# A change to a kernel

A Trainium2 kernel in Tile. Each change is traced through the code before it is run; then its result is given, and at the end why.

## The inputs

From the reference program:

~~~python
D_MODEL = 1024
BATCH = 1
SEQ = 512
DEPTH = 1
DEC_BATCH = 1
DEC_SEQ = 64
PAST_LEN = 1024
CHUNK = 64
EPS = 1e-6
D_FF = 4096
SSD_HEADS = 16
SSD_HEAD_DIM = 64
SSD_WIDTH = SSD_HEADS * SSD_HEAD_DIM
SSD_GROUPS = 4
SSD_STATE = 128
SSD_CONV = 4
SSD_CONV_DIM = SSD_WIDTH + 2 * SSD_GROUPS * SSD_STATE
ATT_HEADS = 8
ATT_HEAD_DIM = 64
ATT_WIDTH = ATT_HEADS * ATT_HEAD_DIM
ATT_LEFT_CHUNKS = 8
ATT_PAST = ATT_LEFT_CHUNKS * CHUNK
REL_CLIP = 128
MLSTM_HEADS = 4
MLSTM_HEAD_DIM = 128
MLSTM_WIDTH = MLSTM_HEADS * MLSTM_HEAD_DIM
IN_SIZES = (SSD_WIDTH, SSD_CONV_DIM, SSD_HEADS,
            ATT_WIDTH, ATT_WIDTH, ATT_WIDTH,
            MLSTM_WIDTH, MLSTM_WIDTH, MLSTM_WIDTH, MLSTM_WIDTH, MLSTM_HEADS, MLSTM_HEADS,
            3 * D_MODEL)
IN_DIM = sum(IN_SIZES)
kernel_name = "hybrid_streaming_ssd_band_mlstm_step"
~~~

The reference program's inputs, by name, type and shape:

~~~text
x_prompt: float32 [1, 512, 1024]
x_sample: float32 [1, 64, 1024]
cache_attn_k: float32 [1, 1, 512, 8, 64]
cache_attn_v: float32 [1, 1, 512, 8, 64]
state_ssd: float32 [1, 1, 16, 64, 128]
state_ssd_conv: float32 [1, 1, 3, 2048]
state_mlstm_c: float32 [1, 1, 4, 128, 128]
state_mlstm_n: float32 [1, 1, 4, 128]
state_mlstm_m: float32 [1, 1, 4]
norm_ffn1: float32 [1, 1024]
w_ffn1_in: float32 [1, 1024, 8192]
w_ffn1_out: float32 [1, 4096, 1024]
norm_mix: float32 [1, 1024]
w_in: float32 [1, 1024, 9752]
ssd_conv_w: float32 [1, 4, 2048]
ssd_conv_b: float32 [1, 2048]
ssd_dt_bias: float32 [1, 16]
ssd_a_log: float32 [1, 16]
ssd_d: float32 [1, 16]
ssd_norm: float32 [1, 1024]
attn_rel_bias: float32 [1, 257, 8]
mlstm_gate_bias: float32 [1, 8]
mlstm_norm: float32 [1, 512]
w_proj_ssd: float32 [1, 1024, 1024]
w_proj_attn: float32 [1, 512, 1024]
w_proj_mlstm: float32 [1, 512, 1024]
w_out: float32 [1, 1024, 1024]
norm_ffn2: float32 [1, 1024]
w_ffn2_in: float32 [1, 1024, 8192]
w_ffn2_out: float32 [1, 4096, 1024]
final_norm: float32 [1024]
~~~

## The kernel

This version passes the check below. Parts that the changes do not touch are left out, as marked.

~~~python
from collections import deque
from contextlib import ExitStack, contextmanager, nullcontext
from functools import partial
import numpy as np
import concourse.bass as bass
import concourse.tile as tile
from concourse import mybir
from concourse.masks import make_identity
F32 = mybir.dt.float32
F32R = mybir.dt.float32r
AF = mybir.ActivationFunctionType
ALU = mybir.AluOpType
AX = mybir.AxisListType
T = 576
TP = 512
HALVES = ((0, 256), (256, 320))
CH = [(0, 128), (128, 128), (256, 128), (384, 128), (512, 64)]
NB = 63
NS = 115
FH = 288
NPLAIN = 4
BUFS = {"g": 9, "t": 5, "P": 4, "Q": 2, "bias": 2}
FBUFS = {"P": 5, "g": 5, "s": 3}
WBUFS = {"wr": 5, "wx": 4, "wy": 2, "ph": 6, "pl": 6}
PBUFS = {"s": 2, "x": 2, "v": 1}
NWARM = 14
AHEAD = 5
EVAC = 300
NGATES = {10: 0, 11: 4}
STAY = (8, 9, 10, 11)
ORDER = [(c[0], int(c[1])) for c in "a0 a1 m0 s0 a2 a3 s1 m1 s2 m2 s3 m3".split()]
TC = {"schedule_with_timeline_sim": True}
C_G1, C_GM, C_GS, C_G2, C_GF = 0, 8, 16, 24, 32
C_D = 40
C_CW = 48
C_CB = 112
C_ML = 128
C_GB = 132
C_AL = 183
C_M0 = 134
C_CS = 135
C_N = 203
O_Z, O_X, O_B, O_C, O_DT = 0, 1024, 2048, 2560, 3072
O_AQ, O_AK, O_AV = 3088, 3600, 4112
O_MQ, O_MK, O_MV, O_MO, O_MI, O_MF = 4624, 5136, 5648, 6160, 6672, 6676
O_GS, O_GA, O_GM = 6680, 7704, 8728
class Rows(list):
    def __getitem__(self, at):
        p, k, t = at
        return super().__getitem__(k)[p, t]
class Hybrid:
    def __init__(self, ctx, tc, I, O):
        self.tc, self.nc, self.I, self.O = tc, tc.nc, I, O
        self.op = None
        self.stay = {}
        self.plan = []
        self.splan = []
        self.ahead = {}
        self.between = None
        self.b_i = 0
        self.behind = 0
        self.jobs, self.gap, self.side = deque(), 0, iter(())
        nc = self.nc
        self.const = ctx.enter_context(tc.tile_pool(name="const", bufs=1))
        self.dram = ctx.enter_context(tc.tile_pool(name="scr", bufs=1, space=bass.MemoryType.DRAM))
        c = self.const
        self.R1 = c.tile([128, 8, T], F32, name="R1")
        self.rs = c.tile([128, T], F32, name="rs")
        self.small = ctx.enter_context(tc.tile_pool(name="small", bufs=8, reuse_waits="tile"))
        self.wt = ctx.enter_context(tc.tile_pool(name="wt", bufs=1, reuse_waits="tile"))
        self.xs = self.dram.tile([128, 8, T], F32, name="xs")
        self.ys = [self.dram.tile([128, T], F32, name=f"ys{i}") for i in range(16)]
        self.gs = [self.dram.tile([128, T], F32, name=f"gs{i}") for i in range(24)]
        self.scr = self.dram.tile([24, T], F32, name="scr_rows")
    @contextmanager
    def pools(self, name, **which):
        with ExitStack() as s:
            for n, kw in which.items():
                kw = kw or {}
                setattr(self, n, s.enter_context(self.tc.tile_pool(name=name + n, bufs=1, reuse_waits="tile", **kw)))
            yield
    PS = dict(space=bass.MemoryType.PSUM)
    def operand_tiles(self, pool):
        TG, ops = {}, {}
        for group in ((self.T_X1,), (self.T_X4,), (self.T_X3, self.T_A11), (self.T_A22,), (self.T_A21, self.T_X2)):
            n = len(group)
            hl = [pool.tile([128, n, 4, FH], F32R, name=f"T{p}{n}{group[0]}") for p in "HL"]
            TG[group[0]] = hl
            for i, t in enumerate(group):
                ops[t] = [v[:, i, :, :] for v in hl]
        return TG, ops
    def pair_of(self, pool, shape, names):
        return [pool.tile(shape, F32R, name=n) for n in names]
    @contextmanager
    def ffn_phase(self, name):
        with self.wide(name), self.pools(name, tp=None, wp=None):
            self.mixer = False
            self.TG, self.T = self.operand_tiles(self.tp)
            self.hidden = ExitStack()
            self.hidden_tiles(name)
            yield
            self.hidden.close()
    @contextmanager
    def wide(self, name):
        with self.pools(name, acc=self.PS, psp=self.PS):
            self.pbufs = {"x": 2}
            self.banks, self.bank_i = 6, 0
            yield
    def hidden_tiles(self, name):
        self.hidden.close()
        self.hidden.enter_context(self.pools(name, yp=dict(side="right"), qp=dict(side="right")))
        self.sqp = self.qp, {"na": 1, "sq": 2}
        self.YH, self.YL = self.pair_of(self.yp, [128, 8, T], ("YH", "YL"))
    def t(self, tag, shape=(128, T)):
        pool = self.gp if tag == "g" else self.fp
        return pool.tile(list(shape), F32, name=tag, tag=tag, bufs=BUFS[tag])
    def P(self, shape=(128, T)):
        pool, bufs = (self.fp, BUFS["P"]) if self.mixer else (self.wp, FBUFS["P"])
        return pool.tile(list(shape), F32, name="P", tag="P", bufs=bufs)
    def Q(self, shape=(128, 5, 128)):
        return self.fp.tile(list(shape), F32, name="Q", tag="Q", bufs=BUFS["Q"])
    def unit(self, shape, tag, bufs):
        return self.fp.tile(list(shape), F32, name=tag, tag=tag, bufs=bufs)
    def b(self, step, r0):
        i = 2 + self.b_i % 2 * 3
        self.b_i += 1
        self.nc.scalar.dma_start(self.R1[:, i:i + 2, :], self.rows(r0, 128, step))
        return [self.R1[:, i + j, :] for j in range(3)]
    def bank(self):
        i = self.bank_i % self.banks
        self.bank_i += 1
        return self.acc.tile([128, 512], F32, name="acc", tag=f"acc{i}", bufs=1)
    def half_bank(self, i):
        return self.acc.tile([128, 512], F32, name="acc", tag=f"acc{i}", bufs=1)[:, :FH]
    def ps(self, tag):
        return self.psp.tile([128, 512], F32, name="ps_" + tag, tag=tag, bufs=self.pbufs[tag])
    def squares(self, tag):
        pool, bufs = self.sqp
        if pool is self.op:
            return self.op.tile([128, T], F32, name=bufs[tag], tag=bufs[tag], bufs=2)[:, :320]
        return pool.tile([128, 320], F32, name=tag, tag=tag, bufs=bufs[tag])
    def sm(self):
        return self.small.tile([128, 8], F32, name="sm", tag="sm")
    def setup(self):
        nc, c = self.nc, self.const
        self.cst = c.tile([128, C_N], F32, name="cst")
        self.ones = c.tile([128, 128], F32, name="ones")
        nc.gpsimd.memset(self.ones, 1.0)
        self.mhalf = c.tile([128, 1], F32, name="mhalf")
        nc.gpsimd.memset(self.mhalf, -0.5)
        nc.gpsimd.tensor_tensor(self.sm()[:, 0:2], self.ones[:, 0:2], self.mhalf.broadcast_to([128, 2]), op=ALU.pow)
        warm = self.ps("x")
        for _ in range(NWARM):
            nc.tensor.matmul(warm[:, :128], self.ones, self.ones, start=True, stop=True)
        self.ident = c.tile([128, 128], F32, name="ident")
        make_identity(nc, self.ident)
        self.mask = c.tile([128, 128], F32, name="mask")
        nc.gpsimd.affine_select(out=self.mask, in_=self.ones, compare_op=ALU.is_ge, fill=0.0,
                                base=0, pattern=[[1, 128]], channel_multiplier=-1)
        self.zero = c.tile([128, 3], F32, name="zero")
        nc.gpsimd.memset(self.zero, 0.0)
    def weights(self, desc):
        if desc in self.ahead:
            return self.ahead.pop(desc)
        i = len(self.plan)
        self.plan.append(desc)
        return [self.weight_half(i, c) for c in (0, 512)]
    def weight_half(self, i, c):
        w = self.ring("wr")
        self.wload = self.nc.sync.dma_start(w, self.I["wblk"][i][:, c:c + 512]).ins
        return self.parts(w)
    def ring(self, tag, dt=F32, shape=(128, 512)):
        pool = self.gp if tag == "wy" else self.wt
        return pool.tile(list(shape), dt, name=tag, tag=tag, bufs=WBUFS[tag])
    def parts(self, src):
        return self.split(src, self.ring("ph", F32R), self.ring("pl", F32R))
    def col(self, name, n0):
        return (name, 0, 1024, n0, 128), [(0, 128, 8)]
    def matmuls(self, ps, h, parts, c0, step, nk, xh, xl, k0, ks=None):
        nc = self.nc
        a, n = HALVES[h]
        for k in ks or range(nk):
            o = k * step + c0
            hi, lo = parts[o // 512]
            wsl = slice(o % 512, o % 512 + 128)
            for i, (wt, xx) in enumerate(((hi, xh), (hi, xl), (lo, xh))):
                last = nc.tensor.matmul(ps[:, :n], wt[:, wsl], xx[:, k0 + k, a:a + n],
                                        start=(k == 0 and i == 0), stop=(k == nk - 1 and i == 2))
        return last.ins
    def gemm(self, tiles, xh, xl, k0=0, half_major=False, order=(0, 1), between=None):
        if half_major:
            wt = {}
            for h in order:
                if h == order[0] and between:
                    a, n = HALVES[h]
                    made = []
                    for desc, outs in tiles:
                        wt[desc] = self.weights(desc)
                        made.append((wt[desc], self.bank(), outs[0][1]))
                    for group in (made[:2], made[2:]):
                        for k in range(8):
                            for parts, ps, _ in group:
                                last = self.matmuls(ps, h, parts, 0, 128, 8, xh, xl, k0, (k,))
                    with self.tc.issue_after(last):
                        between()
                    for _, ps, evac in made:
                        evac(h, ps[:, :n], slice(a, a + n))
                    continue
                for desc, outs in tiles:
                    if desc not in wt:
                        wt[desc] = self.weights(desc)
                    for c0, evac in outs:
                        a, n = HALVES[h]
                        ps = self.bank()
                        self.matmuls(ps, h, wt[desc], c0, desc[4], desc[2] // 128, xh, xl, k0)
                        evac(h, ps[:, :n], slice(a, a + n))
            return
        for desc, outs in tiles:
            wt = self.weights(desc)
            for c0, evac in outs:
                for h in range(2):
                    a, n = HALVES[h]
                    ps = self.bank()
                    self.matmuls(ps, h, wt, c0, desc[4], desc[2] // 128, xh, xl, k0)
                    evac(h, ps[:, :n], slice(a, a + n))
    def split(self, src, hi, lo):
        self.cast = self.nc.scalar.copy(hi, src).ins
        self.nc.vector.tensor_tensor(lo, src, hi.bitcast(F32), op=ALU.subtract)
        return hi, lo
    def sumsq(self, x, k, h, acc, first=None):
        nc = self.nc
        a, n = HALVES[h]
        if first is True or first is None and k == 0:
            nc.scalar.activation(acc[:, :n], x[:, k, a:a + n], AF.Square)
            return
        sq = self.squares("sq")
        nc.scalar.activation(sq[:, :n], x[:, k, a:a + n], AF.Square)
        nc.vector.tensor_tensor(acc[:, :n], acc[:, :n], sq[:, :n], op=ALU.add)
    def rsqrt(self, r, src, m, scale, eps=1e-6):
        nc = self.nc
        first = nc.vector.tensor_scalar(r[:, :m], src, scale, eps, op0=ALU.mult, op1=ALU.add)
        second = nc.gpsimd.tensor_tensor(r[:, :m], r[:, :m], self.mhalf.broadcast_to([128, m]), op=ALU.pow)
        return first.ins, second.ins
    def total(self, sqs, n, pt):
        for c in range((n + 127) // 128):
            L = min(128, n - c * 128)
            for i, sq in enumerate(sqs):
                last = self.nc.tensor.matmul(pt[:L, c:c + 1], sq[:, c * 128:c * 128 + L], self.ones[:, 0:1],
                                             start=(i == 0), stop=(i == len(sqs) - 1))
        return last.ins
    def spread(self, pt, n):
        nc = self.nc
        r = self.sm()
        m = n // 128
        first = self.rsqrt(r, pt[:, :m], m, 1.0 / 1024)
        if n % 128:
            nc.vector.tensor_scalar(r[:64, m:m + 1], pt[:64, m:m + 1], 1.0 / 1024, 1e-6, op0=ALU.mult, op1=ALU.add)
            nc.gpsimd.tensor_tensor(r[:64, m:m + 1], r[:64, m:m + 1], self.mhalf[:64], op=ALU.pow)
        ps = self.ps("x")
        self.turned_out(ps, r, n)
        return ps, first
    def turned_out(self, ps, r, n):
        for c in range((n + 127) // 128):
            L = min(128, n - c * 128)
            self.nc.tensor.matmul(ps[:, c * 128:c * 128 + L], r[:L, c:c + 1].broadcast_to([L, 128]),
                                  self.ident[:L, :L], start=True, stop=True)
    def scaled(self, x, g0, hi, lo, k, sl, tile=False):
        nc = self.nc
        g = self.cst[:, g0 + k:g0 + k + 1]
        x = x if tile else x[:, k, sl]
        first = nc.scalar.activation(hi[:, k, sl], x, AF.Copy, scale=g)
        nc.vector.scalar_tensor_tensor(lo[:, k, sl], x, g, hi[:, k, sl].bitcast(F32),
                                       op0=ALU.mult, op1=ALU.subtract)
        return first.ins
    def norm(self, x, g0, hi, lo):
        nc = self.nc
        with self.tc.high_priority(offset=1500):
            for h, (a, n) in enumerate(HALVES):
                sl = slice(a, a + n)
                acc = self.squares("na")
                for k in range(8):
                    self.scaled(x, g0, hi, lo, k, sl)
                    self.sumsq(x, k, h, acc)
                pt = self.ps("x")
                self.total([acc], n, pt)
                nc.scalar.copy(self.rs[:, sl], self.spread(pt, n)[0][:, :n])
    def norm_first(self, x, g0, hi, lo):
        nc, tc = self.nc, self.tc
        cut = [slice(a, a + n) for a, n in HALVES]
        def behind(*which):
            order = ExitStack()
            for i in which:
                order.enter_context(tc.issue_after(i))
            return order
        def squared(h):
            n = HALVES[h][1]
            acc = self.s0.tile([128, 320], F32, name="na0", tag="na0", bufs=2)[:, :n]
            for k in range(8):
                sq = self.s0.tile([128, 320], F32, name="sq0", tag="sq0", bufs=3)[:, :n] if k else acc
                nc.scalar.activation(sq, x[:, k, cut[h]], AF.Square)
                if k:
                    nc.vector.tensor_tensor(acc, acc, sq, op=ALU.add)
            return acc
        def finish():
            pt, r = self.ps("x"), self.sm()
            with tc.high_priority(offset=1500):
                for h, at in ((0, 0), (1, 2)):
                    self.total([acc[h]], HALVES[h][1], pt[:, at:])
                self.rsqrt(r, pt[:, :4], 4, 1.0 / 1024)
                nc.vector.tensor_scalar(r[:64, 4:5], pt[:64, 4:5], 1.0 / 1024, 1e-6, op0=ALU.mult, op1=ALU.add)
                nc.gpsimd.tensor_tensor(r[:64, 4:5], r[:64, 4:5], self.mhalf[:64], op=ALU.pow)
                for h, at in ((0, 0), (1, 2)):
                    ps = self.ps("x")
                    self.turned_out(ps, r[:, at:], HALVES[h][1])
                    nc.scalar.copy(self.rs[:, cut[h]], ps[:, :HALVES[h][1]])
        with behind(self.cast_first[0]):
            for k in range(8):
                scaled = self.scaled(x, g0, hi, lo, k, cut[0])
        with behind(scaled, self.cast_first[1]):
            acc = [squared(0)]
        for k in range(8):
            scaled = self.scaled(x, g0, hi, lo, k, cut[1])
        with behind(scaled):
            acc.append(squared(1))
        yield
        finish()
    def norm_out(self, x, g0, out):
        nc = self.nc
        with self.tc.high_priority(offset=1500):
            for h in (1, 0):
                a, n = HALVES[h]
                sl = slice(a, a + n)
                acc = self.squares("na")
                pt = self.ps("x")
                for k in range(8):
                    if h == 0 and k == 7:
                        sq = self.squares("sq")
                        nc.scalar.activation(sq[:, :n], x[:, k, sl], AF.Square)
                        self.total([acc, sq], n, pt)
                    else:
                        self.sumsq(x, k, h, acc)
                    nc.scalar.activation(x[:, k, sl], x[:, k, sl], AF.Copy, scale=self.cst[:, g0 + k:g0 + k + 1])
                if h:
                    self.total([acc], n, pt)
                    ps, _ = self.spread(pt, n)
                    rb = self.rs[:, :320]
                    nc.scalar.copy(rb, ps[:, :n])
                else:
                    r = self.sm()
                    self.rsqrt(r, pt[:, :2], 2, 1.0 / 1024)
        tr = [self.bank() for _ in range(4)]
        for k in range(8):
            for c in range(2):
                nc.tensor.transpose(tr[2 * c + k // 4][:, (k % 4) * 128:(k % 4 + 1) * 128],
                                    x[:, k, c * 128:(c + 1) * 128], self.ident)
        for i in range(4):
            o = self.ring("wr")
            if i % 2:
                nc.vector.tensor_scalar(o, tr[i], r[:, i // 2:i // 2 + 1], None, op0=ALU.mult)
            else:
                nc.scalar.activation(o, tr[i], AF.Copy, scale=r[:, i // 2:i // 2 + 1])
            eng = nc.sync if i % 2 else nc.scalar
            eng.dma_start(out[0][i // 2 * 128:(i // 2 + 1) * 128, i % 2 * 512:(i % 2 + 1) * 512], o)
        a, n = HALVES[1]
        sl = slice(a, a + n)
        for k in range(8):
            eng = nc.gpsimd if k % 2 else nc.vector
            eng.tensor_tensor(x[:, k, sl], x[:, k, sl], rb, op=ALU.mult)
            if k % 4 == 3:
                nc.sync.dma_start(out[1].rearrange("(k p) t -> p k t", p=128)[:, k - 3:k + 1, :], x[:, k - 3:k + 1, sl])
    def operands(self, x, g0, kk):
        nc = self.nc
        put = lambda src, t: self.split(src, *(v[:, :, kk, :] for v in self.TG[t]))
        buf = lambda tag: self.op.tile([128, 2, FH], F32, name=tag, tag=tag, bufs=2)
        b1, b2 = buf("xk"), buf("xk")
        for xk, k in ((b1, kk), (b2, kk + 4)):
            nc.vector.scalar_tensor_tensor(xk.rearrange("p h t -> p (h t)"), x[:, k, :],
                                           self.cst[:, g0 + k:g0 + k + 1], self.rs, op0=ALU.mult, op1=ALU.mult)
        put(b1[:, 0:1, :], self.T_X4)
        put(b2[:, 1:2, :], self.T_X1)
        d1 = buf("xd")
        nc.vector.tensor_tensor(d1, b1, b2[:, 1:2, :].broadcast_to([128, 2, FH]), op=ALU.subtract)
        put(d1, self.T_X3)
        d2 = buf("xd")
        nc.vector.tensor_tensor(d2[:, 0, :], b1[:, 1, :], b1[:, 0, :], op=ALU.subtract)
        nc.vector.tensor_tensor(d2[:, 1, :], b2[:, 0, :], b1[:, 0, :], op=ALU.subtract)
        put(d2, self.T_A21)
        d3 = buf("xd")[:, 0:1, :]
        nc.vector.tensor_tensor(d3, b2[:, 1:2, :], b2[:, 0:1, :], op=ALU.subtract)
        put(d3, self.T_A22)
    T_X3, T_A11, T_A21, T_X2, T_A22, T_X4, T_X1 = range(7)
    def fetch_sums(self, desc):
        nc = self.nc
        i = len(self.splan)
# ... lines 395 to 404 left out
        def add():
            with self.tc.issue_after(self.sums_after):
                nc.gpsimd.dma_start(x12, src[:, 1:3, :], accum_op=ALU.add)
        return {"x12": x12, "src": src}, add
    def fetch(self, raw):
        for q in (2, 3, 0) if self.mixer else (0, 2, 3):
            raw[q] = self.ring("wr")
            self.nc.sync.dma_start(raw[q], raw["src"][:, q, :])
    def operand(self, raw, t):
        x12 = raw["x12"]
        add = lambda o, one, two: self.nc.gpsimd.tensor_tensor(o, one, two, op=ALU.add)
# ... lines 416 to 425 left out
        return self.parts({self.T_X1: x12[:, 0, :], self.T_X2: x12[:, 1, :], self.T_X3: x3, self.T_X4: x4,
                           self.T_A11: raw[0], self.T_A22: raw[2], self.T_A21: raw[3]}[t])
    def stream(self, seq, order, banks):
        uses = [(n - d, t) for n in range(len(seq) + 1) for d, t in order if 0 <= n - d < len(seq)]
        raw, ops, st, begin = {}, {}, {}, {}
        def make(n, t):
            for m in range(n, min(n + 3, len(seq))):
                if m not in raw:
                    raw[m], begin[m] = self.fetch_sums(seq[m][0])
                if m in begin and (m < n + 2 or t == self.T_X3):
                    begin.pop(m)()
                if m < n + 2 and 0 not in raw[m]:
                    self.fetch(raw[m])
            ops[n, t] = self.operand(raw[n], t)
# ... lines 440 to 453 left out
    def pairs(self, seq):
        nc = self.nc
        order = ((0, self.T_X1), (0, self.T_A11), (1, self.T_A22), (0, self.T_X4), (0, self.T_X3), (1, self.T_X2),
                 (0, self.T_A21))
        H = (slice(0, FH), slice(FH, T))
        def tmp(ps, scale):
            o = self.gp.tile([128, FH], F32, name="uv", tag="uv", bufs=4)
            with self.tc.high_priority(offset=EVAC):
                nc.scalar.activation(o, ps, AF.Copy, scale=scale)
            return o
        def emit(ps, scale, other=None, op=None):
            def go(dst, a=0, b=FH, func=None):
                with self.tc.high_priority(offset=EVAC):
                    if other is None:
                        nc.scalar.activation(dst, ps[:, a:b], func or AF.Copy, scale=scale)
                        return
                    nc.vector.scalar_tensor_tensor(dst, ps[:, a:b], scale, other[:, a:b], op0=ALU.mult, op1=op)
                if func:
                    nc.scalar.activation(dst, dst, func)
            return go
# ... lines 474 to 495 left out
    def tick(self):
        next(self.side, None)
        if self.gap:
            self.gap -= 1
        while not self.gap and self.jobs:
            gap = next(self.jobs[0], None)
            if gap is None:
                self.jobs.popleft()
            else:
                self.gap = gap
    def drain(self):
        for _ in self.side:
            pass
        for job in self.jobs:
            for _ in job:
                pass
        self.jobs.clear()
    def plain(self, tiles, half_major=False):
        def evac(scale, put):
            def go(h, ps, sl):
                def emit(dst, a=0, b=None, func=None):
                    b = ps.shape[1] if b is None else b
                    self.nc.vector.scalar_tensor_tensor(dst, ps[:, a:b], scale, self.rs[:, sl.start + a:sl.start + b],
                                                        op0=ALU.mult, op1=ALU.mult)
                    if func:
                        self.nc.scalar.activation(dst, dst, func)
                put(h, sl, emit)
            return go
        self.gemm([((name, 0, 1024, c, 128), [(0, evac(scale, put))]) for (name, c), scale, put in tiles],
                  self.XH, self.XL, half_major=half_major)
    def product(self, ps, ops, moving, start):
        self.tick()
        hi, lo = ops
        th, tl = moving
        for kk in range(4):
            wsl = slice(kk * 128, (kk + 1) * 128)
            for i, (wt, xx) in enumerate(((hi, th), (hi, tl), (lo, th))):
                self.nc.tensor.matmul(ps, wt[:, wsl], xx[:, kk, :], start=(start and kk == 0 and i == 0),
                                      stop=(kk == 3 and i == 2), skip_group_check=True)
    def swiglu(self, done):
        nc = self.nc
        s = {}
        def on(t, ps):
            if t == self.T_X1:
                s["g"] = self.wp.tile([128, 2, FH], F32, name="g", tag="g", bufs=FBUFS["g"])
# ... lines 541 to 559 left out
    def residual(self, x, m, done):
        parts = {self.T_X1: (0, 1, 0.5), self.T_A11: (0, 1, 0.5), self.T_X3: (1, 1, -0.5), self.T_X4: (1, 0, 0.5),
                 self.T_A22: (1, 0, -0.5), self.T_A21: (1, 1, 0.5), self.T_X2: (0, 0, 0.5)}
        def on(t, ps):
            e, h, scale = parts[t]
            o = x[:, 2 * m + e, h * FH:(h + 1) * FH]
            self.nc.vector.scalar_tensor_tensor(o, ps, scale, o, op0=ALU.mult, op1=ALU.add)
            if t == self.T_X2 and done:
                done()
        return on
# ... lines 570 to 587 left out
    def hidden_parts(self, slot, g):
        self.split(g.rearrange("p h t -> p (h t)"), self.YH[:, slot, :], self.YL[:, slot, :])
        yield 1
    def ffn(self, x, g0, win, wout, name, last=(0, 1)):
        nc = self.nc
        rs = self.rs
        def evac_a(box):
            def go(h, ps, sl):
                s = self.op.tile([128, 320], F32, name="s", tag="s", bufs=FBUFS["s"])
                n = ps.shape[1]
                nc.vector.tensor_tensor(s[:, :n], ps, rs[:, sl], op=ALU.mult)
                nc.scalar.activation(s[:, :n], s[:, :n], AF.Silu)
                turn = nc.gpsimd.tensor_tensor(s[:, :n], s[:, :n], rs[:, sl], op=ALU.mult)
                if box is boxes[1]:
                    self.sums_after = turn.ins
                box[h] = s
            return go
        def evac_b(box):
            def go(h, ps, sl):
                n = ps.shape[1]
                if h == 0:
                    box["g"] = self.wp.tile([128, 2, FH], F32, name="g", tag="g", bufs=FBUFS["g"])
                g = box["g"].rearrange("p h t -> p (h t)")
                nc.vector.tensor_tensor(g[:, sl], ps, box[h][:, :n], op=ALU.mult)
            return go
        def evac_o(ot):
            def go(h, ps, sl):
                nc.vector.scalar_tensor_tensor(x[:, ot, sl], ps, 0.5, x[:, ot, sl], op0=ALU.mult, op1=ALU.add)
            return go
        def at(c, j):
            return (8 * c + (j if c == 3 else j % 2 * 4 + j // 2)) * 128
        boxes = [{} for _ in range(NPLAIN)]
        tiles = []
        for j, box in enumerate(boxes):
            tiles.append(((win, 0, 1024, at(0, j), 128), [(0, evac_a(box))]))
            tiles.append(((win, 0, 1024, 4096 + at(0, j), 128), [(0, evac_b(box))]))
        with self.pools(name, op=None):
            self.gemm(tiles[:3], self.YH, self.YL, half_major=True, between=self.between)
            self.between = None
            for k in range(4):
                self.operands(x, g0, k)
                self.gemm(tiles[3 + k:4 + k], self.YH, self.YL)
                if k == 1:
                    self.loads_after = self.wload
            self.gemm(tiles[7:], self.YH, self.YL)
        if name == "a":
            self.early_pool.close()
        def second_tiles():
            self.hidden.close()
            self.hidden.enter_context(self.pools(name, yp=dict(side="right")))
            _, self.T2 = self.operand_tiles(self.yp)
        second_tiles()
        got, free = {}, [True]
        def flush():
            if not free[0]:
                return
            for c, j in sorted(got):
                if c == 3:
                    self.jobs.append(self.hidden_parts(j, got.pop((c, j))))
                elif j % 2 == 0 and (c, j + 1) in got:
                    self.jobs.append(self.hidden_operands(j // 2, got.pop((c, j)), got.pop((c, j + 1))))
                    if j == 6:
                        free[0] = False
        def unit(c, j):
            def done(g):
                got[c, j] = g
                flush()
            return (win, 0, 4096 + at(c, j), at(c, j)), self.T, self.swiglu(done)
        def out(c, m):
            def done():
                free[0] = True
                if c == 2:
                    self.hidden_tiles(name)
                flush()
            return (wout, 1024 * c, 256 * m, 256 * m + 128), self.T2, self.residual(x, m, done if m == 3 else None)
        for j, box in enumerate(boxes):
            got[0, j] = box["g"]
        flush()
        seq = [unit(0, j) for j in range(NPLAIN, 8)]
        for c in range(1, 4):
            seq += [unit(c, j) for j in range(2)] + [out(c - 1, m) for m in range(4)] + [unit(c, j) for j in range(2, 8)]
        order = ((0, self.T_X1), (1, self.T_A22), (0, self.T_A11), (1, self.T_A21), (0, self.T_X3), (1, self.T_X2),
                 (0, self.T_X4))
        self.stream(seq, order, lambda n: {self.T_X1: n % 3, self.T_A11: 3, self.T_X4: 4 + n % 2})
        self.drain()
        for i in (6, 7):
            tiles = [((wout, i * 512, 512, j * 256, 256), [(0, evac_o(2 * j)), (128, evac_o(2 * j + 1))])
                     for j in range(4)]
            n = 1 if i == 7 else 4
            self.gemm(tiles[:n], self.YH, self.YL, k0=(i % 2) * 4)
            self.gemm(tiles[n:], self.YH, self.YL, k0=(i % 2) * 4, half_major=True, order=last)
    def gates(self, pre):
# ... lines 680 to 683 left out
        ps = self.ps("x")
# ... lines 685 to 689 left out
        S = X[:, :, 0:20]
# ... lines 691 to 712 left out
        ps = self.ps("x")
# ... lines 714 to 720 left out
        ps, ps2 = self.ps("x"), self.ps("s")
# ... lines 722 to 729 left out
        ms = self.small.tile([128, 8], F32, name="ms", tag="ms", bufs=1)
# ... lines 731 to 746 left out
        mo = self.small.tile([128, 2], F32, name="mo", tag="mo", bufs=1)
# ... lines 748 to 753 left out
        ps = self.ps("x")
# ... lines 755 to 758 left out
    def rows(self, r0, n, step=0):
        return bass.AP(self.scr.tensor, self.scr.offset + r0 * T, [[0, n]] + [[step * T, 2]] * bool(step) + [[1, T]])
    def attn_gemm(self, i):
        nc = self.nc
        out, count = {}, {}
        def put(then):
            def go(h, sl, emit):
                if then not in out:
                    out[then] = self.t("g")
                emit(out[then][:, sl])
                count[then] = count.get(then, 0) + 1
                if count[then] == 2 and then != "q":
                    nc.sync.dma_start(self.O[then][i * 128:(i + 1) * 128, :], out[then])
            return go
        tiles = [(("w_in", O_AQ + i * 128), 0.125, put("q")),
                 (("w_in", O_AK + i * 128), 1.0, put("k")), (("w_in", O_AV + i * 128), 1.0, put("v"))]
        return tiles, out
    def tok_major(self, src, dst, c0=0, s0=512):
        nc = self.nc
        ps = self.ps("x")
        for c in range(4):
            nc.tensor.transpose(ps[:, c * 128:(c + 1) * 128], src[:, c * 128:(c + 1) * 128], self.ident)
        with self.tc.high_priority(offset=EVAC):
            nc.scalar.copy(dst[:, 0:4, c0:c0 + 128], ps.rearrange("p (c f) -> p c f", f=128))
        ps2 = self.ps("x")
        nc.tensor.transpose(ps2[0:64, 0:128], src[:, s0:s0 + 64], self.ident)
        with self.tc.high_priority(offset=EVAC):
            nc.vector.tensor_copy(dst[0:64, 4, c0:c0 + 128], ps2[0:64, 0:128])
    def attn(self, i, t):
        nc = self.nc
        q, kT, vT = t["q"], t["k"], t["v"]
        H = (slice(0, 64), slice(64, 128))
# ... lines 791 to 806 left out
        y = self.t("t")
        def scaled(P, nk, total):
            r = self.sm()
            nc.vector.reciprocal(r[:, 0:1], total)
            nc.scalar.activation(P[:, :nk], P[:, :nk], AF.Copy, scale=r[:, 0:1])
        def turned(P, nk):
            PT = self.Q()
            for k0 in range(0, nk, 512):
                pt = self.ps("x")
                n = min(512, nk - k0)
                L = min(n, 128)
# ... lines 818 to 859 left out
        for c in range(4):
            PT = [turned(P, 128 * (c + 1)) for P in Ps]
# ... lines 862 to 870 left out
        PT = turned(Ps[0], 576)
# ... lines 872 to 883 left out
        def put(key, func=None):
            def go(hf, sl, emit):
                if key not in out:
                    out[key] = self.t("g")
                emit(out[key][:, sl], func=func)
            return go
        tiles = [(("w_in", off + h * 128), sc, put(d, f))
                 for off, d, sc, f in ((O_MK, "k", 128 ** -0.5, None), (O_MV, "v", 1.0, None), (O_MQ, "q", 1.0, None),
                                       (O_MO, "o", 0.5, AF.Tanh))]
        return tiles, out
    def ml(self, h, t):
        nc = self.nc
        q, k, v, o = t["q"], t["k"], t["v"], t["o"]
        nmB, eiB, _ = self.b(4, 16 + h)
# ... lines 898 to 907 left out
        D = self.P()
# ... lines 909 to 930 left out
        C = None
        for c, (a, n) in enumerate(CH):
            if c == 4:
                C = C0
# ... lines 935 to 949 left out
            C = C2
# ... lines 951 to 1013 left out
        def zed(j, col):
            return ("w_in", col), 1.0, lambda h, sl, emit: emit(self.R1[:, j, sl])
        tiles = [conv("B", 8 + g, O_B + g * 128), conv("C", 12 + g, O_C + g * 128),
                 conv("x0", 2 * g, O_X + g * 256), conv("x1", 2 * g + 1, O_X + g * 256 + 128),
                 zed(0, O_Z + g * 256), zed(1, O_Z + g * 256 + 128)]
        return tiles, out
    def ssd(self, g, t):
# ... lines 1021 to 1028 left out
        last = nc.scalar.activation(self.R1[:, 0, :], self.R1[:, 0, :], AF.Silu)
# ... lines 1030 to 1036 left out
        ps = self.ps("s")
# ... lines 1038 to 1042 left out
        ps = self.ps("s")
# ... lines 1044 to 1049 left out
        for j in range(2):
# ... lines 1051 to 1114 left out
            D = self.cst[:, C_D + 2 * g + j:C_D + 2 * g + j + 1]
# ... lines 1116 to 1132 left out
            R = self.R1[:, j, :]
# ... lines 1134 to 1148 left out
    def ssd_norm(self):
        self.nc.sync.dma_start(self.O["co"], self.co)
        yield 2
        for (a, n), acc in zip(HALVES, self.ss):
            pt = self.ps("x")
            self.total([acc], n, pt)
            yield 1
            self.nc.scalar.copy(self.rs[:, a:a + n], self.spread(pt, n)[0][:, :n])
            yield 1
    def merge_gates(self, i):
        nc = self.nc
        def put(n):
            box = []
            def go(h, sl, emit):
                if not box:
                    box.append(self.t("g"))
                emit(box[0][:, sl], func=AF.Tanh)
                box.append(h)
                if n in STAY:
                    self.stay[n] = box[0]
                elif len(box) == 3:
                    nc.sync.dma_start(self.gs[n], box[0])
            return go
        return [(("w_in", O_GS + n * 128), 0.5, put(n)) for n in (2 * i, 2 * i + 1)]
    def merge(self):
        nc, tc = self.nc, self.tc
        def rows():
            return [Rows(self.mp.tile([128, T], F32R, name=f"Y{v}", tag=f"{v}{i}", bufs=1) for i in range(8)) for v in "HL"]
        ys = [self.mp.tile([128, T], F32, name="y", tag="y", bufs=4) for _ in range(4)]
        YH, YL = rows()
        merged = self.mp.tile([128, 8, T], F32, name="merged")
        ZH, ZL = [Rows(self.xp.tile([128, T], F32R, name=f"Z{v}{i}") for i in range(8)) for v in "HL"]
        def load(src):
            y = ys.pop() if ys else self.mp.tile([128, T], F32, name="y", tag="y", bufs=4)
            nc.gpsimd.dma_start(y, src)
            return y
        gates = deque((8 * b + n) for b in (1, 2, 0) for n in range(8))
        loaded = deque()
        def fill(n):
            while gates and len(loaded) < n:
                i = gates.popleft()
                if i in STAY:
                    y = self.stay[i]
                else:
                    y = self.t("g")
                    self.last = nc.gpsimd.dma_start(y, self.gs[i]).ins
                loaded.append((i, y))
        def put(n, branch):
            box = {}
            def go(h, ps, sl):
                if not box:
                    i, box["t"] = loaded.popleft()
                    assert i == 8 * branch + n
                    fill(5)
                t = box["t"][:, sl]
                o = merged[:, n, sl] if branch == 1 else t
                nc.vector.scalar_tensor_tensor(o, t, 1.0, ps, op0=ALU.add, op1=ALU.mult)
                if branch != 1:
                    nc.gpsimd.tensor_tensor(merged[:, n, sl], merged[:, n, sl], t, op=ALU.add)
            return go
        def heads(*which):
            for i in which:
                y = self.early[i] if i < 4 else load(self.ys[i])
                if i < 4:
                    self.split(y, YH[:, i, :], YL[:, i, :])
                else:
                    self.scaled(y, C_ML - 4, YH, YL, i, slice(0, T), tile=True)
        def half(branch, which):
            w = ("w_proj_attn", "w_proj_mlstm")[branch - 1]
            for m in which:
                self.gemm([((w, 0, 512, m * 256, 256), [(e * 128, put(2 * m + e, branch)) for e in range(2)])],
                          YH, YL, k0=4 * branch - 4)
        def ssd(which):
            for k in which:
                y = load(self.ys[8 + k])
                nc.vector.scalar_tensor_tensor(y, y, self.cst[:, C_GS + k:C_GS + k + 1], self.rs,
                                               op0=ALU.mult, op1=ALU.mult)
                self.split(y, ZH[:, k, :], ZL[:, k, :])
        with tc.high_priority(offset=1500):
# ... lines 1228 to 1238 left out
        tiles = [(("w_proj_ssd", 0, 1024, n * 128, 128), [(0, put(n, 0))]) for n in range(8)]
        self.gemm(tiles[:4], ZH, ZL)
        with tc.issue_after(self.last):
            for k in range(0, 8, 2):
                nc.gpsimd.dma_start(self.R1[:, k:k + 2, :], self.xs[:, k:k + 2, :])
        self.gemm(tiles[4:5], ZH, ZL)
        self.gemm(tiles[5:], ZH, ZL, half_major=True)
        XH, XL = rows()
        for a, n in HALVES:
            for k in range(8):
                sl = slice(a, a + n)
                self.split(merged[:, k, sl], XH[:, k, sl], XL[:, k, sl])
        def res(n):
            def go(h, ps, sl):
                nc.vector.scalar_tensor_tensor(self.R1[:, n, sl], ps, 0.5, self.R1[:, n, sl], op0=ALU.mult, op1=ALU.add)
            return go
        tiles = [(("w_out", 0, 1024, n * 128, 128), [(0, res(n))]) for n in range(8)]
        self.gemm(tiles[:3], XH, XL, half_major=True)
        self.gemm(tiles[3:5], XH, XL)
        self.gemm(tiles[5:], XH, XL, half_major=True)
    def run(self):
        nc, tc = self.nc, self.tc
        x = self.R1
        with self.ffn_phase("a"):
# ... lines 1263 to 1267 left out
            self.plan += first[:2]
            parts = {}
            nc.sync.dma_start(self.cst, self.I["cst"])
            parts[0, 0] = self.weight_half(0, 0)
            self.cast_first = [self.cast]
            for k in range(0, 8, 2):
                eng = nc.sync if k == 2 else nc.scalar
                eng.dma_start(x[:, k:k + 2, 0:256], xin[:, k:k + 2, 0:256])
            for i, c in ((1, 0), (0, 512), (1, 512)):
                parts[i, c] = self.weight_half(i, c)
            self.cast_first.append(self.cast)
            nc.scalar.activation(self.sm(), self.ones[:, 0:8], AF.Silu)
            for i in range(2):
                self.ahead[first[i]] = [parts[i, c] for c in (0, 512)]
            self.ahead[first[2]] = self.weights(first[2])
            for k in range(0, 8, 4):
                nc.sync.dma_start(x[:, k:k + 4, 256:576], xin[:, k:k + 4, 256:576])
            steps = self.norm_first(x, C_G1, self.YH, self.YL)
            next(steps)
            self.between = lambda: next(steps, None)
            self.ffn(x, C_G1, "w_ffn1_in", "w_ffn1_out", "a")
            for a, n in HALVES:
                for k in range(0, 8, 2):
                    nc.sync.dma_start(self.xs[:, k:k + 2, a:a + n], x[:, k:k + 2, a:a + n])
        self.mixer = True
        with self.pools("m", gp=dict(side="right")):
            with self.pools("m", tp=None):
                self.TG, self.T = self.operand_tiles(self.tp)
                self.co = self.gp.tile([128, 16, 6], F32, name="co")
                self.TM = self.gp.tile([128, 5, 128], F32, name="TM")
# ... lines 1298 to 1302 left out
        with self.ffn_phase("c"):
            self.norm(x, C_G2, self.YH, self.YL)
            self.ffn(x, C_G2, "w_ffn2_in", "w_ffn2_out", "c", last=(1, 0))
            self.norm_out(x, C_GF, (self.O["y0"], self.O["y1"]))
        assert (len(self.plan), len(self.splan)) == (NB, NS), (len(self.plan), len(self.splan))
    def branches(self, x):
# ... lines 1309 to 1311 left out
        with self.wide("m0"), self.pools("m0", xp=None, op=None):
# ... lines 1313 to 1315 left out
            tiles = [t for u in ORDER[:2] for t in got[u][0]]
            self.plain(tiles[:3], half_major=True)
            for n, t in enumerate(tiles[3:]):
                self.operands(x, C_GM, n)
                self.plain([t])
            self.operands(x, C_GM, 3)
            pre = self.R1[:, 0, :]
            def put_gate(h, sl, emit):
                emit(pre[:, sl])
                nc.vector.tensor_scalar(pre[:, sl], pre[:, sl], self.cst[:, C_GB:C_GB + 1], None, op0=ALU.add)
            self.plain([(("gate", 0), 1.0, put_gate)])
        with self.pools("m", acc=self.PS, psp=self.PS, fp=None):
            self.pbufs = PBUFS
            self.sqp = self.fp, {"sq": 2}
            na = self.fp.tile([128, T], F32, name="sumsq")
            self.ss = [na[:, a:a + n] for a, n in HALVES]
            def queue(n):
                self.jobs.append(units[ORDER[n][0]][1](ORDER[n][1], got[ORDER[n]][1]))
                if n == len(ORDER) - 1:
                    self.jobs.append(self.ssd_norm())
            queue(0)
            queue(1)
# ... lines 1338 to 1352 left out
_INS = {"xT": (1024, T), "wblk": (NB, 128, 1024), "sblk": (NS, 128, 2048), "cst": (128, C_N), "bias": (128, 8, 256), "ckT": (512, 512),
        "cv": (512, 512), "s0": (128, 1024), "mc0": (4, 128, 129)}
_OUTS = {"y0": (256, 1024), "y1": (1024, T - 256), "k": (512, T), "v": (512, T), "s": (2, 128, 1024), "co": (128, 16, 6),
         "c": (2, 4, 128, 129), "m": (4, 2)}
def build(tc, I, O):
    with ExitStack() as ctx:
        k = Hybrid(ctx, tc, I, O)
        k.run()
    return k.plan, k.splan
# ... lines 1362 to 1375 left out
    for i, (n, r0, nr, c0, ncol) in enumerate(plan):
# ... lines 1377 to 1407 left out
def unpack(r):
    y1, k, v = (np.ascontiguousarray(r[n].T) for n in ("y1", "k", "v"))
    y = np.concatenate([r["y0"], y1], axis=0)
    res = [y[:TP].reshape(1, TP, 1024), y[TP:].reshape(1, 64, 1024)]
    for i, sl in enumerate((slice(0, TP), slice(TP, T))):
        n = sl.stop - sl.start
        res += [k[sl].reshape(1, 1, n, 8, 64), v[sl].reshape(1, 1, n, 8, 64),
                r["s"][i].T.reshape(1, 1, 16, 64, 128),
                r["co"][:, :, 3 * i:3 * i + 3].transpose(2, 1, 0).reshape(1, 1, 3, 2048),
                r["c"][i, :, :, :128].reshape(1, 1, 4, 128, 128), r["c"][i, :, :, 128].reshape(1, 1, 4, 128),
                r["m"][:, i].reshape(1, 1, 4)]
    return tuple(np.ascontiguousarray(x) for x in res)
def kernel(**inputs):
    import concourse.bacc as bacc
    from concourse.bass_utils import run_bass_kernel_spmd
    nc = bacc.Bacc("TRN2", target_bir_lowering=False, num_devices=1, dynamic_dma_scratch_size=8192)
    I = {k: nc.dram_tensor("in_" + k, s, F32, kind="ExternalInput").ap() for k, s in _INS.items()}
    O = {k: nc.dram_tensor("out_" + k, s, F32, kind="ExternalOutput").ap() for k, s in _OUTS.items()}
    with tile.TileContext(nc, **TC) as tc:
        plan = build(tc, I, O)
    arrays = {"in_" + k: v for k, v in pack(plan, inputs).items()}
    r = run_bass_kernel_spmd(nc, [arrays], core_ids=[0]).results[0]
    return unpack({k: r["out_" + k] for k in _OUTS})
~~~

## The check

Each version is built for the chip and then run in the instruction-level simulator with its race detector on. The run must end, and the outputs must be finite and agree with the reference within bounds. A version can fail by a data race, a semaphore race, a deadlock, NaN or inf, wrong values, a read of memory that it has not written, or a refusal by the build. The simulator fills memory that was never written with NaN and refuses most reads of bytes that still belong to an earlier tile. Tile gives a tile its slot at its first write; tiles of one tag take their slots in the order in which the code first writes them, while other ready work may be reordered; a deadlock over slots is found when the kernel is built.

## Change 1, to the kernel above

~~~diff
--- before.py
+++ after.py
@@ -201,8 +201,6 @@
                         for k in range(8):
                             for parts, ps, _ in group:
                                 last = self.matmuls(ps, h, parts, 0, 128, 8, xh, xl, k0, (k,))
-                    with self.tc.issue_after(last):
-                        between()
                     for _, ps, evac in made:
                         evac(h, ps[:, :n], slice(a, a + n))
                     continue
@@ -212,7 +210,11 @@
                     for c0, evac in outs:
                         a, n = HALVES[h]
                         ps = self.bank()
-                        self.matmuls(ps, h, wt[desc], c0, desc[4], desc[2] // 128, xh, xl, k0)
+                        for ks in (range(4), range(4, 8)) if between else (None,):
+                            last = self.matmuls(ps, h, wt[desc], c0, desc[4], desc[2] // 128, xh, xl, k0, ks)
+                            if between and ks.start == 0:
+                                with self.tc.issue_after(last):
+                                    between()
                         evac(h, ps[:, :n], slice(a, a + n))
             return
         for desc, outs in tiles:
@@ -301,18 +303,6 @@
                 if k:
                     nc.vector.tensor_tensor(acc, acc, sq, op=ALU.add)
             return acc
-        def finish():
-            pt, r = self.ps("x"), self.sm()
-            with tc.high_priority(offset=1500):
-                for h, at in ((0, 0), (1, 2)):
-                    self.total([acc[h]], HALVES[h][1], pt[:, at:])
-                self.rsqrt(r, pt[:, :4], 4, 1.0 / 1024)
-                nc.vector.tensor_scalar(r[:64, 4:5], pt[:64, 4:5], 1.0 / 1024, 1e-6, op0=ALU.mult, op1=ALU.add)
-                nc.gpsimd.tensor_tensor(r[:64, 4:5], r[:64, 4:5], self.mhalf[:64], op=ALU.pow)
-                for h, at in ((0, 0), (1, 2)):
-                    ps = self.ps("x")
-                    self.turned_out(ps, r[:, at:], HALVES[h][1])
-                    nc.scalar.copy(self.rs[:, cut[h]], ps[:, :HALVES[h][1]])
         with behind(self.cast_first[0]):
             for k in range(8):
                 scaled = self.scaled(x, g0, hi, lo, k, cut[0])
@@ -323,7 +313,20 @@
         with behind(scaled):
             acc.append(squared(1))
         yield
-        finish()
+        pt, r = self.ps("x"), self.sm()
+        with tc.high_priority(offset=1500):
+            for h, at in ((0, 0), (1, 2)):
+                self.total([acc[h]], HALVES[h][1], pt[:, at:])
+            self.rsqrt(r, pt[:, :4], 4, 1.0 / 1024)
+            nc.vector.tensor_scalar(r[:64, 4:5], pt[:64, 4:5], 1.0 / 1024, 1e-6, op0=ALU.mult, op1=ALU.add)
+            nc.gpsimd.tensor_tensor(r[:64, 4:5], r[:64, 4:5], self.mhalf[:64], op=ALU.pow)
+        yield
+        with tc.high_priority(offset=1500):
+            for h, at in ((0, 0), (1, 2)):
+                ps = self.ps("x")
+                self.turned_out(ps, r[:, at:], HALVES[h][1])
+                nc.scalar.copy(self.rs[:, cut[h]], ps[:, :HALVES[h][1]])
+        yield
     def norm_out(self, x, g0, out):
         nc = self.nc
         with self.tc.high_priority(offset=1500):
~~~

### Trace

1. The diff, hunk by hunk.
 - Hunk 1 (`gemm`, first half) deletes `with self.tc.issue_after(last): between()`, which stood between the matmuls of `made` and their `evac` calls. It bears on whatever `between` writes: `pt`, `r`, `ps` of tag `x`, and `self.rs`.
 - Hunk 2 (`gemm`, other half) cuts each tile's matmuls into `range(4)` and `range(4, 8)` when `between` is set, and calls `between()` after the first part. It touches the `acc` banks and the `ks` argument.
 - Hunk 3 deletes the local `finish` from `norm_first`.
 - Hunk 4 replaces the `finish()` call with two stages, each ended by a `yield`: sums with `rsqrt`, then `turned_out` with the copies into `self.rs`.

2. Who calls, with which values. `ffn` calls `self.gemm(tiles[:3], self.YH, self.YL, half_major=True, between=self.between)`. The list alternates `evac_a` and `evac_b`, so `tiles[:3]` is a0, b0, a1, each with one output at `c0` 0. `order` is `(0, 1)`. `run` sets `self.between = lambda: next(steps, None)` after one `next(steps)`, so the generator stands at its first `yield`, past both `squared` calls.

3. Does the split of the matmuls in hunk 2 break an accumulation group? With `ks = range(4)`, `start=(k == 0 and i == 0)` is true once, at k=0; with `range(4, 8)`, `stop=(k == nk - 1 and i == 2)` is true at k=7, as `nk` is 1024 // 128 = 8. Eight k of three products each land in the same `ps`. The calls in between write tag `x`, and the Trainium skill's PSUM page limits what a first matmul clears to its own bank and quadrants, so the sum left open at k=3 keeps its bits. `wide` has 6 `acc` banks and 2 `x` banks, 8 in all; h=0 takes acc0 to acc2 and h=1 takes acc3 to acc5. The group survives.

4. Does the other form of the loop still run? With `between` None the tuple is `(None,)`, `ks or range(nk)` gives all `nk` values of k, and `if between and ks.start == 0` stops before `ks.start`. Closed for every other half-major call.

5. Does the generator run out or stop short? The yields are y1 (squares), y2 (`rsqrt`), y3 (copies). `run` reaches y1. At h=1, tile a0 reaches y2, tile b0 reaches y3, and tile a1 gets the default None from `next(steps, None)`. All stages are emitted. `acc` holds both halves before y1, and `pt` and `r` live on as generator locals. In stage 2, `pt`, `ps`, `ps` need three tiles of tag `x` with 2 buffers; the third can follow `pt`, whose readers, `rsqrt` and the `tensor_scalar`, are emitted already. That closes the `x` slots.

6. Columns in stage 1: h=0 fills `pt` columns 0 and 1, and h=1, with 320 tokens, fills columns 2, 3 and 4, the last on 64 rows. `rsqrt` reads `pt[:, :4]`, and the two next lines column 4 on `[:64]`. These are the same expressions as in the deleted `finish`, each operand in the memory it had. Closed.

7. What went with the block deleted by hunk 1? Before, `between()` emitted all of `finish`, ending in `nc.scalar.copy(self.rs[:, cut[h]], ps[:, :HALVES[h][1]])` for both halves, and only then came `evac(h, ps[:, :n], slice(a, a + n))`. Now the h=0 branch goes straight from its matmuls to `evac`.

8. Does an h=0 evacuation read `rs`? `evac_a` runs `nc.vector.tensor_tensor(s[:, :n], ps, rs[:, sl], op=ALU.mult)` and later the GpSimd multiply by `rs[:, sl]`. For a0 at h=0, `sl` is 0:256 and `rs` is `self.rs`. `evac_b` reads `box[h]`, not `rs`. So a0 and a1 read `rs[:, 0:256]` with the generator still at y1.

9. Could something else have written `rs` by then? `__init__` only creates the tile. The printed `setup` lines write `ones`, an `sm` tile, `mhalf`, `ident`, `mask`, `zero` and matmul `warm`; `cst` is loaded in `run`. The printed start of `run` writes `cst`, weights, `x` and an `sm` tile. Part of `run`, lines 1263 to 1267, is left out; no claim is made on it, though even a placeholder there could not hold this norm's value, since `acc` is computed afterwards. In `norm_first` the only write of `rs` is in stage 2. `norm`, `norm_out` and `ssd_norm` come later.

10. Could the scheduler move the write ahead of the read? Dependencies are taken from the order in which the code emits accesses. The read of `rs[:, 0:256]` is emitted first, so the copy into the same bytes is a later write that has to follow the read. No `high_priority` reverses that.

11. The second half, traced likewise. a0 at h=1: `range(4)`, stage 1, `range(4, 8)`, then `evac` reads `rs[:, 256:576]`. Stage 2 is called only inside b0's trip, so this read too precedes the first write. a1 at h=1 reads after stage 2 and is right. Three of the four `evac_a` calls in this `gemm` are early.

12. The `s` tag, briefly: 3 buffers, first writes in the order a0h0, a1h0, a0h1, a1h1. The fourth needs a slot back, and a0h0's last reader is b0's `evac` at h=0, emitted earlier. No slot cycle from this change.

13. Weighing. The matmul split, generator count, banks and slots close. The early reads of `rs` in steps 8 and 11 are fixed by program order and occur on every schedule. The very first consumer, a0 at h=0, takes `rs[:, 0:256]` when no printed line has written it, and those bytes are NaN in the simulator. The forecast is a failure on the read of never-written memory; NaN spreading to `s` and `g` would only be its consequence, and a refusal by the build over a tile read before its first write is a lesser possibility.

Verdict before the run: it reads memory that it has not written, or goes out of bounds (chance of passing: 3 in 100).

### Result

The version read memory that it had not written, or went out of bounds.

~~~text
RuntimeError: Attempt to read data for sbuf tensor rs_61 (id: 7) accessed memory that's uninitialized
~~~

## Trying a fix

Steps 8 and 11 found this fault: `rs_61` is the tile `self.rs`, read by three `evac_a` calls before stage 2 writes it. The repair must emit every evacuation after both stages; holding them inside `gemm` keeps the norm between the second half's matmuls.

~~~diff
--- before.py
+++ after.py
@@ -190,5 +190,5 @@
     def gemm(self, tiles, xh, xl, k0=0, half_major=False, order=(0, 1), between=None):
         if half_major:
-            wt = {}
+            wt, late = {}, []
             for h in order:
                 if h == order[0] and between:
@@ -202,6 +202,5 @@
                             for parts, ps, _ in group:
                                 last = self.matmuls(ps, h, parts, 0, 128, 8, xh, xl, k0, (k,))
-                    for _, ps, evac in made:
-                        evac(h, ps[:, :n], slice(a, a + n))
+                    late += [(evac, h, ps[:, :n], slice(a, a + n)) for _, ps, evac in made]
                     continue
                 for desc, outs in tiles:
@@ -216,5 +215,10 @@
                                 with self.tc.issue_after(last):
                                     between()
-                        evac(h, ps[:, :n], slice(a, a + n))
+                        if between:
+                            late.append((evac, h, ps[:, :n], slice(a, a + n)))
+                        else:
+                            evac(h, ps[:, :n], slice(a, a + n))
+            for evac, *args in late:
+                evac(*args)
             return
         for desc, outs in tiles:
~~~

All six evacuations now follow both copies into `rs`. They hold six accumulators, exactly acc0 to acc5, and no seventh is asked for first. The order a0, b0, a1 within each half is kept, so `box[h]` and `g` exist, and the fourth `s` follows the last reader of the first. The remaining risk is a fault in the interleaved norm that the early stop hid; its operands match the old `finish`, so it weighs little. Chance of passing: 91 in 100.

The patched version passed the check.

The passing run agrees with the cause: holding the evacuations back until `rs` is written cures the fault (the patched version was not run on a chip). The three hunks were tested only together. The norm's two stages stay among the second half's matmuls. What is given up is the early place of five evacuations: `gemm` could emit them once b0's trip at h=1 has called stage 2, but they now follow a1's matmuls in the code too.

## Why change 1 failed

Tile takes its dependencies from the order in which the code emits accesses, so it cannot put a write ahead of a read of the same bytes that the code emitted first. Before change 1, `between()` emitted the whole of `finish`, both copies into `self.rs` included, ahead of the h=0 evacuations, and that protected every reader in this `gemm`.

A chip would be harmed too (not run): by the code it would scale by whatever SBUF held.

The trace in hindsight. The forecast was right. Steps 7 and 8 decided it, and step 11, recounted, holds: of the four `evac_a` calls, a0 and a1 at h=0 and a0 at h=1 come before the copies, and a1 at h=1 after. The bank count (6 and 2) and the three yields also hold. Step 9 set aside the left-out lines of `run`; the message settles that no unseen line had written all the bytes of `rs` that were read. It settles too the doubt in step 13, since the build finished and the simulator objected. The split groups of step 3 stand unchanged in the patched version and pass there.

To carry over. When the code that emits a producer is moved later, list every read of its result and check that the writes of the bytes it reads are emitted before it; here that includes every `evac_a` call, in each half.
